# A change to a kernel

A Trainium2 kernel in Tile for eight cores. Each change is traced through the code before it is run; then its result is given, and at the end why.

## The inputs

From the reference program:

~~~python
D_MODEL = 1024
BATCH = 1
SEQ = 256
DEPTH = 2
HEAD_DIM = 64
N_HEADS = D_MODEL // HEAD_DIM
D_MIX = N_HEADS * HEAD_DIM
H_A = N_HEADS // 2
H_B = N_HEADS - H_A
H_C = N_HEADS // 2
H_D = N_HEADS - H_C
D_FF = 256 * ((8 * D_MODEL + 3 * 256 - 1) // (3 * 256))
FFN_RES_WEIGHT = 0.5
Q_BLOCK = 128
MOBA_BLOCK = 256
MOBA_TOPK = 3
MOBA_Q_BLOCK = 64
DILATED_BRANCHES = ((128, 1), (512, 4), (2048, 16))
ROPE_THETA = 10000.0
RMS_EPS = 1e-6
N_EVEN = (DEPTH + 1) // 2
N_ODD = DEPTH // 2
kernel_name = 'hybrid_sb_moba_fox_dilated_macaron'
_drawn_inputs = setup_float32
def setup_float32(seed: int = 0) -> dict:
    key = jax.random.key(0)
    ks = jax.random.split(key, 20)
    def normal(k, shape, scale):
        return jax.random.normal(k, shape, jnp.float32) * scale
    def gain(k, shape):
        return 1.0 + 0.02 * jax.random.normal(k, shape, jnp.float32)
    return {
        'x': normal(ks[0], (BATCH, SEQ, D_MODEL), 1.0),
        'norm_ffn1': gain(ks[1], (DEPTH, D_MODEL)),
        'ffn1_w_gate': normal(ks[2], (DEPTH, D_MODEL, D_FF), D_MODEL ** -0.5),
        'ffn1_w_up': normal(ks[3], (DEPTH, D_MODEL, D_FF), D_MODEL ** -0.5),
        'ffn1_w_down': normal(ks[4], (DEPTH, D_FF, D_MODEL), D_FF ** -0.5),
        'norm_mix': gain(ks[5], (DEPTH, D_MODEL)),
        'w_in_ab': normal(ks[6], (N_EVEN, D_MODEL, 3 * D_MIX), D_MODEL ** -0.5),
        'g_q_b': gain(ks[7], (N_EVEN, HEAD_DIM)),
        'g_k_b': gain(ks[8], (N_EVEN, HEAD_DIM)),
        'w_in_cd': normal(ks[9], (N_ODD, D_MODEL, 3 * D_MIX + H_C), D_MODEL ** -0.5),
        'b_f': normal(ks[10], (N_ODD, H_C), 0.1),
        'g_q_c': gain(ks[11], (N_ODD, HEAD_DIM)),
        'g_k_c': gain(ks[12], (N_ODD, HEAD_DIM)),
        'g_q_d': gain(ks[13], (N_ODD, HEAD_DIM)),
        'g_k_d': gain(ks[14], (N_ODD, HEAD_DIM)),
        'w_out': normal(ks[15], (DEPTH, D_MIX, D_MODEL), D_MIX ** -0.5),
        'norm_ffn2': gain(ks[16], (DEPTH, D_MODEL)),
        'ffn2_w_gate': normal(ks[17], (DEPTH, D_MODEL, D_FF), D_MODEL ** -0.5),
        'ffn2_w_up': normal(ks[18], (DEPTH, D_MODEL, D_FF), D_MODEL ** -0.5),
        'ffn2_w_down': normal(ks[19], (DEPTH, D_FF, D_MODEL), D_FF ** -0.5),
    }
def setup_float32(seed=0):
    import zlib
    import numpy as np
    out = dict(_drawn_inputs(seed))
    spreads = {}
    factors = {'norm_ffn1': 4.433,
     'norm_mix': 3.46,
     'g_q_b': 8.0,
     'g_k_b': 8.0,
     'b_f': 6.388,
     'g_q_c': 21.405,
     'g_k_c': 22.801,
     'g_q_d': 8.0,
     'g_k_d': 8.0,
     'norm_ffn2': 5.673}
    for name, (base, spread) in spreads.items():
        noise = np.random.default_rng([zlib.crc32(name.encode()), seed]).standard_normal(out[name].shape)
        drawn = base * np.exp(spread * noise) if base else spread * noise
        out[name] = __import__('jax').numpy.asarray(drawn.astype(out[name].dtype))
    for name, factor in factors.items():
        out[name] = (out[name] * factor).astype(out[name].dtype)
    return out
def setup_inputs():
    return {k: jnp.asarray(v).astype(jnp.bfloat16) for k, v in setup_float32(0).items()}
~~~

## The kernel

This version passes the check below.

~~~python
import numpy as np
import ml_dtypes
import concourse.bass as bass
from concourse import mybir
ALL = ("core_a", "core_b", "hbm")
BF = mybir.dt.bfloat16
F16 = mybir.dt.float16
F32 = mybir.dt.float32
ACT = mybir.ActivationFunctionType
ALU = mybir.AluOpType
AX = mybir.AxisListType
EPS = 1e-6
NEG = -1.0e30
HSC = 1.0 / 16.0
GROUPS = [list(range(8))]
def input_shard_spec():
    return {
        "ffn1_w_gate": (None, None, ALL),
        "ffn1_w_up": (None, None, ALL),
        "ffn1_w_down": (None, None, ALL),
        "ffn2_w_gate": (None, None, ALL),
        "ffn2_w_up": (None, None, ALL),
        "ffn2_w_down": (None, None, ALL),
        "norm_mix": (None, ALL),
        "norm_ffn2": (None, ALL),
        "w_out": (None, None, ALL),
        "b_f": (None, ALL),
    }
def _tables():
    i = np.arange(128)
    ident = np.eye(128)
    tri = (i[:, None] <= i[None, :]).astype(np.float64)
    causal = np.where(i[None, :] <= i[:, None], 0.0, NEG)
    strict = np.where(i[None, :] < i[:, None], 0.0, NEG)
    def mult(d):
        m = (d <= 128).astype(int) + ((d % 4 == 0) & (d <= 512)) + ((d % 16 == 0) & (d <= 2048))
        return np.where(d >= 0, m, 0)
    d_diag = i[:, None] - i[None, :]
    lm = [np.where(mult(d) > 0, np.log(np.maximum(mult(d), 1)), NEG) for d in (128 + d_diag, d_diag)]
    hi = [m.astype(ml_dtypes.bfloat16).astype(np.float64) for m in lm]
    lo = [np.where(m < -1.0, 0.0, m - h) for m, h in zip(lm, hi)]
    b = np.concatenate([ident, tri, causal, strict, hi[0], hi[1], lo[0], lo[1]], axis=1)
    inv = 1.0 / (10000.0 ** (np.arange(0, 64, 2, dtype=np.float32) / 64))
    ang = np.arange(256, dtype=np.float32)[:, None] * inv[None, :].astype(np.float32)
    cos, sin = np.cos(ang), np.sin(ang)
    cs = np.concatenate([cos, cos, -sin, sin], axis=1).reshape(2, 128, 128).transpose(1, 0, 2)
    return b.astype(ml_dtypes.bfloat16), np.ascontiguousarray(cs.astype(np.float32))
def kernel(tc, ins, outs):
    nc = tc.nc
    btab, cstab = _tables()
    btab_d = nc.inline_tensor(btab, name="btab")
    cs_d = nc.inline_tensor(cstab, name="cstab")
    x_in, out = ins["x"][0], outs[0][0]
    with tc.sbuf_pool(name="cst", bufs=1) as cst, tc.sbuf_pool(name="wp", bufs=3) as wp, \
            tc.sbuf_pool(name="wk", bufs=2) as wk, tc.psum_pool(name="pp", bufs=1) as pp:
        def T(shape, dt, name):
            return cst.tile(shape, dt, name=name)
        def W(shape, dt, name, bufs=2):
            return wk.tile(shape, dt, name=name, bufs=bufs)
        xg = [[T([128, 8, 128], F16, f"xg{i}_{h}") for h in range(2)] for i in range(5)]
        sg = [[T([128, 8, 1], F32, f"sg{i}_{h}") for h in range(2)] for i in range(5)]
        og = [[T([128, 8, 128], F16, f"og{i}_{h}") for h in range(2)] for i in range(2)]
        hg = [[[T([128, 8, 128], F16, f"hg{i}_{h}_{c}") for c in range(3)] for h in range(2)] for i in range(4)]
        yg = [T([128, 8, 128], BF, f"yg{h}") for h in range(2)]
        shared = [t[:] for grp in (xg, sg, og) for pair in grp for t in pair] + [t[:] for t in yg]
        shared += [t[:] for f in hg for pair in f for t in pair]
        nc.scalar.preload_act_table_set("exp_and_others")
        bt = T([128, 8, 128], BF, "bt")
        xr = wp.tile([128, 8, 384], BF, name="wdn")[:].rearrange("p a b -> p (a b)")[:, 0:2048].rearrange("p (h c) -> p h c", h=2)
        xo_r = T([128, 2, 128], BF, "xo_r")
        rows = T([8, 128], BF, "rows")
        rows2 = T([5, 128], BF, "rows2")
        grow = T([1, 385], BF, "grow")
        cs = T([128, 2, 128], F32, "cs")
        nc.scalar.dma_start(out=rows[:], in_=ins["norm_ffn1"][0].rearrange("(r c) -> r c", r=8))
        nc.sync.dma_start(out=xr[:, 0, :], in_=x_in[0:128, :])
        nc.scalar.dma_start(out=bt[:, 0, :], in_=btab_d[:, 0:128])
        nc.sync.dma_start(out=xr[:, 1, :], in_=x_in[128:256, :])
        pid = nc.sync.partition_id()
        nc.scalar.dma_start(out=rows2[1:3, :], in_=ins["norm_mix"][:, :])
        nc.scalar.dma_start(out=rows2[3:5, :], in_=ins["norm_ffn2"][:, :])
        ident = bt[:, 0, :]
        ones_r = T([1, 128], BF, "ones_r")
        nc.vector.memset(ones_r[:], 1.0)
        ones_c = T([128, 1], BF, "ones_c")
        nc.vector.memset(ones_c[:], 1.0 / 1024.0)
        ones_f = T([128, 128], F32, "ones_f")
        nc.vector.memset(ones_f[:], 1.0)
        one_t = T([128, 1], F32, "one_t")
        nc.vector.memset(one_t[:], 1.0)
        mhalf = T([128, 4], F32, "mhalf")
        nc.vector.memset(mhalf[:], -0.5)
        zer = T([128, 256], F32, "zer")
        nc.gpsimd.memset(zer[:], 0.0)
        nge = [T([128, (h + 1) * 128 + 1], F32, f"cum{h}") for h in range(2)]
        qk5 = [T([128, 5, 64], F32, f"qk5{h}") for h in range(2)]
        for h in range(2):
            nc.gpsimd.memset(qk5[h][:, 1, :], 0.0)
            nc.vector.memset(nge[h][:, (h + 1) * 128:(h + 1) * 128 + 1], 1.0)
        ss0 = [T([128, 1], F32, f"ss0_{h}") for h in range(2)]
        loads = []
        free = 15
        def load(out_ap, in_ap):
            ld = nc.sync.dma_start(out=out_ap, in_=in_ap)
            if len(loads) >= free:
                depth = 4
                tc.add_manual_dep(ld.ins, loads[-depth].ins.name,
                                  mybir.DependencyInfo(mybir.DependencyClass.Sync, mybir.DependencyReason.DATA),
                                  reason="pace weight loads")
            loads.append(ld)
        def load_ffn(nm, l):
            gf = wp.tile([128, 16 * 354 + 32], BF, name="wgu")
            g = gf[:, 0:16 * 354].rearrange("p (k s n) -> p k s n", k=8, s=2)
            if (nm, l) == ("ffn1", 1):
                for h in range(2):
                    nc.scalar.activation(g[:, 2 * h:2 * h + 2, :, 0:256], xr[:, h, :].rearrange("p (a b c) -> p a b c", a=2, b=2),
                                         ACT.Square, scale=1.0 / 32.0, accum_out=ss0[h][:])
            d = wp.tile([128, 8, 384], BF, name="wdn")
            nc.vector.memset(g[:, :, :, 352:354], 0.0)
            nc.vector.memset(gf[:, 16 * 354:], 0.0)
            srcs = [ins[f"{nm}_w_{s}"][l].rearrange("(r p) c -> p r c", p=128) for s in ("gate", "up")]
            for k in range(0, 8, 2):
                for s in range(2):
                    load(g[:, k:k + 2, s, 0:352], srcs[s][:, k:k + 2, :])
            dsrc = ins[f"{nm}_w_down"][l].rearrange("(r j) n -> j r n", j=352)
            dm = dsrc[0:336].rearrange("(p c) r n -> p r c n", c=3)
            dv = d[:].rearrange("p r (c n) -> p r c n", c=3)
            for k in range(0, 8, 2):
                load(dv[0:112, k:k + 2], dm[:, k:k + 2])
            load(dv[112:117], dsrc[336:351].rearrange("(p c) r n -> p r c n", c=3))
            load(dv[117:118, :, 0], dsrc[351:352])
            return gf, d
        def load_qkv(l):
            nm, nf = ("w_in_ab", 0) if l == 0 else ("w_in_cd", 1)
            w = cst.tile([128, 8, 384 + nf], BF, name=f"wq{l}")
            src = ins[nm][0].rearrange("(r p) c -> p r c", p=128)
            for t in range(3):
                for s in range(2):
                    col = pid * 64 + (t * 1024 + s * 512)
                    at = (2 * t + s) * 64 + (nf if t == 2 else 0)
                    load(w[:, :, at:at + 64], src[:, :, bass.ds(col, 64)])
            if nf:
                load(w[:, :, 256:257], src[:, :, bass.ds(pid + 3072, 1)])
            return w
        def load_out(l):
            w = cst.tile([128, 8, 128], BF, name=f"wo{l}")
            for s in range(2):
                load(w[s * 64:(s + 1) * 64], ins["w_out"][l][s * 512:(s + 1) * 512, :].rearrange("(r p) c -> p r c", p=64))
            return w
        NB = 5
        junk = pp.tile([128, 512], F32, name="junk", bufs=1)
        def bank(shape, dt):
            n = int(np.prod(shape[1:]))
            t = pp.tile([128, 512 if dt == F32 else 1024], dt, name="bank", bufs=NB)[0:shape[0], 0:n]
            return t.rearrange("p (a b) -> p a b", a=shape[1]) if len(shape) == 3 else t
        w_ffn = {}
        w_ffn[0] = load_ffn("ffn1", 0)
        wq, wo = {}, {}
        nc.sync.dma_start(out=rows2[0:1, :], in_=ins["norm_ffn1"][1:2, bass.ds(pid * 128, 128)])
        nc.sync.dma_start(out=xo_r[:], in_=x_in.rearrange("(h p) c -> p h c", h=2)[:, :, bass.ds(pid * 128, 128)])
        wq[0] = load_qkv(0)
        for n, nm in enumerate(("g_q_b", "g_k_b", "g_q_c", "g_q_d", "g_k_c", "g_k_d")):
            nc.sync.dma_start(out=grow[:, n * 64:(n + 1) * 64], in_=ins[nm][:, :])
        nc.sync.dma_start(out=grow[:, 384:385], in_=ins["b_f"][:, :])
        load(cs[:], cs_d[:, :, :])
        load(bt[:, 1:8, :], btab_d[:, 128:1024].rearrange("p (a c) -> p a c", a=7))
        wo[0] = load_out(0)
        w_ffn[1] = load_ffn("ffn2", 0)
        w_ffn[2] = load_ffn("ffn1", 1)
        wq[1] = load_qkv(1)
        wo[1] = load_out(1)
        class Engine:
            def __init__(self, key, eng):
                self.key, self.eng = key, eng
            def __getattr__(self, op):
                def call(out, *args, **kw):
                    n = int(np.prod(out.shape[1:]))
                    if self.key == "P":
                        us = n * (0.00205 if args[0].dtype == F32 else 0.00053)
                    elif self.key == "V":
                        if op == "reduce_max" or op == "reduce_sum":
                            n = int(np.prod(args[0].shape[1:]))
                        us = (66 + n * (2 if op == "tensor_tensor_scan" else 1)) / 960.0
                    elif self.key == "S":
                        us = 0.12 + n / 1200.0 + (0.1 if "accum_out" in kw else 0.0)
                    else:
                        us = 0.41 if n > 4 else 0.35 + 0.16 * n
                    if self.key == "P":
                        order.keep_warm()
                    order.use(self.key, us)
                    return getattr(self.eng, op)(out, *args, **kw)
                return call
        class Event:
            t = None
        class Order:
            def __init__(self):
                self.free, self.live, self.now, self.used, self.count, self.half = {}, [], 0.0, set(), 0, 0
            def use(self, key, us):
                self.free[key] = max(self.free.get(key, 0.0), self.now) + us
                self.used.add(key)
            def keep_warm(self):
                idle = self.now - self.free.get("P", self.now)
                if idle > 0.2:
                    for _ in range(min(int(idle * FILL / 0.06), 60)):
                        nc.tensor.matmul(junk[:, 0:128], ident, ident, start=True, stop=True)
                    self.free["P"] = self.now
            def done(self):
                return max([self.now] + [self.free[k] for k in self.used]) + (0.12 if self.used else 0.0)
            def start(self, gen, t=None, half=None):
                self.count += 1
                self.live.append([self.done() if t is None else t, self.half if half is None else half, self.count, gen, None, False])
            def set(self, ev, extra=0.0):
                ev.t = self.done() + extra
                return ev
            def pe(self, ev=None):
                return ("P", ev)
            def run(self):
                while self.live:
                    best = None
                    for e in self.live:
                        if e[4] is not None and e[4].t is None:
                            continue
                        t = max(e[0], e[4].t) if e[4] else e[0]
                        key = (max(t, self.free.get("P", 0.0)) if e[5] else t, e[1], e[2])
                        if best is None or key < best[0]:
                            best = (key, t, e)
                    _, t, e = best
                    self.now, self.used, self.half = t, set(), e[1]
                    try:
                        w = next(e[3])
                    except StopIteration:
                        self.live.remove(e)
                        continue
                    e[0] = self.done()
                    e[5] = isinstance(w, tuple)
                    e[4] = w[1] if e[5] else w
        order = Order()
        P, V, S, G = Engine("P", nc.tensor), Engine("V", nc.vector), Engine("S", nc.scalar), Engine("G", nc.gpsimd)
        LAT, FILL = 1.75, 0.75
        gains, gains2 = T([128, 8], F32, "gains"), T([128, 2, 5], F32, "gains2")
        identf = T([128, 128], F32, "identf")
        ident8 = T([128, 128], F32, "ident8")
        xt = [T([128, 8, 128], F16, f"xt{h}") for h in range(2)]
        ev_x, ev_rr0 = [Event(), Event()], [Event(), Event()]
        rr0 = [W([128, 128], F32, "rr") for _ in range(2)]
        xcur = [None, None]
        def first_gains():
            ps = bank([128, 8], BF)
            P.transpose(ps, rows[:], ident[0:8, 0:8])
            yield
            V.tensor_copy(gains[:], ps)
            V.tensor_copy(identf[:], ident)
        def later_gains():
            ps = bank([128, 5], BF)
            P.transpose(ps, rows2[:], ident[0:5, 0:5])
            yield
            V.tensor_copy(gains2[:, 0, :], ps)
            V.tensor_scalar(gains2[:, 1, :], ps, 0.5 / HSC, None, op0=ALU.mult)
            V.tensor_scalar(ident8[:], ident, 2.0 * HSC, None, op0=ALU.mult)
        def prepare(h):
            for q in range(2):
                ps = bank([128, 4, 128], BF)
                for k in range(4):
                    P.transpose(ps[:, k, :], xr[:, h, (q * 4 + k) * 128:(q * 4 + k + 1) * 128], ident)
                yield
                V.tensor_tensor(xt[h][:, q * 4:q * 4 + 4, :], ps,
                                gains[:, q * 4:q * 4 + 4].unsqueeze(2).to_broadcast([128, 4, 128]), op=ALU.mult)
                if q == 0:
                    V.tensor_scalar(ss0[h][:], ss0[h][:], EPS, None, op0=ALU.add)
            order.set(ev_x[h])
            yield
            yield from row_rstd(ss0[h][:], rr0[h], ev_rr0[h])
        trif = T([128, 128], F32, "trif")
        id16 = T([128, 128], F16, "id16")
        nid16 = T([128, 128], F16, "nid16")
        gb = T([128, 385], F32, "gb")
        CG, SG = {}, {}
        ev_own, ev_rope = [Event(), Event()], Event()
        def own_slice(h):
            ps = bank([128, 128], BF)
            P.transpose(ps, xo_r[:, h, :], ident)
            yield
            xcur[h] = T([128, 128], F32, f"x0_{h}")
            S.copy(xcur[h][:], ps)
            order.set(ev_own[h])
        def rope_tables():
            V.tensor_copy(id16[:], ident)
            V.tensor_scalar(nid16[:], ident, -1.0, None, op0=ALU.mult)
            gps = bank([128, 385], F32)
            P.matmul(gps, ones_r[:], grow[:], start=True, stop=True)
            yield
            S.copy(gb[:], gps)
            yield
            V.tensor_scalar(gb[:, 64:128], gb[:, 64:128], 8.0, None, op0=ALU.mult)
            V.tensor_scalar(gb[:, 256:384], gb[:, 256:384], 8.0, None, op0=ALU.mult)
            for l in range(2):
                g = gb[:, 0:128].rearrange("p (j d) -> p j d", j=2) if l == 0 else \
                    gb[:, 128:384].rearrange("p (j s d) -> p j s d", j=2, s=2)[:, :, 1, :]
                ga = g.rearrange("p j (a d) -> p j a d", a=2)
                for h in range(2):
                    yield
                    CG[l, h] = T([128, 2, 64], F32, f"cg{l}{h}")
                    SG[l, h] = T([128, 2, 64], F32, f"sg{l}{h}")
                    V.tensor_tensor(CG[l, h][:], g, cs[:, h, 0:64].unsqueeze(1).to_broadcast([128, 2, 64]), op=ALU.mult)
                    V.tensor_tensor(SG[l, h][:].rearrange("p j (a d) -> p j a d", a=2), ga[:, :, ::-1, :],
                                    cs[:, h, 64:128].rearrange("p (a d) -> p a d", a=2).unsqueeze(1).to_broadcast([128, 2, 2, 32]),
                                    op=ALU.mult)
            order.set(ev_rope)
            S.copy(trif[:], bt[:, 1, :])
        NX = 50
        ET = mybir.EngineType
        with tc.collective(replica_groups=GROUPS, shared_outs=shared, sems=NX) as cc, \
                tc.manual_schedule(engines={ET.PE, ET.Activation, ET.DVE, ET.Pool}):
            used = [0]
            def gather(dst, src, ev=None, pat="R p f -> S p R f"):
                sem = cc.sems[used[0]]
                used[0] += 1
                inc = cc.remote_dma_broadcast_einops(dst, src, remote_sem=sem, repeat=pat)
                cc.wait_inc(sem, inc, acquire=[dst])
                return order.set(ev or Event(), LAT)
            def power(ss, n, name):
                r = W([128, n], F32, name)
                G.tensor_tensor(r[:], ss, mhalf[:, 0:n], op=ALU.pow)
                return r
            def col_ss(sgt):
                ss = W([128, 1], F32, "ss")
                V.reduce_sum(ss[:], sgt[:].rearrange("p r c -> p (r c)"), axis=AX.X)
                return ss
            def row_rstd(ss, rr, ev):
                if isinstance(ss, tuple):
                    yield ss[1]
                    ss = col_ss(ss[0])[:]
                    yield
                pw = power(ss, 1, "pw")
                yield
                diag = W([128, 128], F32, "diag")
                V.tensor_scalar(diag[:], identf[:], pw[:], None, op0=ALU.mult)
                yield order.pe()
                ps = bank([128, 128], F32)
                P.matmul(ps, ones_f[:], diag[:], start=True, stop=True)
                yield
                S.copy(rr[:], ps)
                order.set(ev)
            def send_x(h, i, gcol, ps, c):
                xs = W([128, 128], F16, "xs", 4)
                sq = W([128, 128], BF, "sq")
                V.tensor_scalar(xs[:], ps, gains2[:, 0 if c == 1.0 else 1, gcol:gcol + 1], None, op0=ALU.mult)
                ev_x, ev_s = gather(xg[i][h][:], xs[:]), Event()
                S.activation(sq[:], ps, ACT.Square, scale=c)
                order.start(send_ss(h, i, sq, ps, c, ev_s))
                yield order.pe(ev_x)
                return ev_s
            def send_ss(h, i, sq, px, c, ev):
                yield
                ps = bank([128, 1], F32)
                P.matmul(ps, sq[:], ones_c[:], start=True, stop=True)
                yield
                sx = W([128, 1], F32, "sx", 4)
                V.tensor_scalar(sx[:], ps, EPS / 8.0, None, op0=ALU.add)
                gather(sg[i][h][:], sx[:], ev)
                xn = W([128, 128], F32, "xcur", 4)
                V.tensor_scalar(xn[:], px, c, None, op0=ALU.mult)
                xcur[h] = xn
            tables = {}
            def tail(h, f, c, gu, rr, ev_rr, ev_free, ev_h):
                yield ev_rr
                M = 118
                tu = W([128, 2, 128], F32, "tu", 5)
                th = W([128, 128], F32, "th", 5)
                if c == 2:
                    V.tensor_tensor(tu[0:M, 0, :], gu[0:M, 0, :], rr[0:M], op=ALU.mult)
                else:
                    V.tensor_tensor(tu[0:M], gu[0:M], rr[0:M].unsqueeze(1).to_broadcast([M, 2, 128]), op=ALU.mult)
                order.set(ev_free)
                if f == 3 and (h, c) == (0, 0):
                    yield tables["back"]
                yield
                S.activation(th[0:M], tu[0:M, 0, :], ACT.Tanh, scale=0.5)
                if c == 2:
                    V.tensor_tensor(tu[0:M, 1, :], gu[0:M, 1, :], rr[0:M], op=ALU.mult)
                    if (h, f) == (1, 2):
                        order.set(tables["tanh"])
                yield
                V.scalar_tensor_tensor(th[0:M], th[0:M], 1.0, tu[0:M, 0, :], op0=ALU.add, op1=ALU.mult)
                hs = W([128, 128], F16, "hs", 6)
                V.scalar_tensor_tensor(hs[0:M], th[0:M], 0.5 * HSC, tu[0:M, 1, :], op0=ALU.mult, op1=ALU.mult)
                gather(hg[f][h][c][0:M], hs[0:M], ev_h)
            def ffn(h, f, xt_ap, ss, last=False, kouter=False):
                rr, ev_rr = (rr0[h], ev_rr0[h]) if f == 0 else (W([128, 128], F32, "rr"), Event())
                ev_h, ev_free = [Event() for _ in range(3)], [Event() for _ in range(3)]
                wg, wd = w_ffn[f]
                gus = {}
                def mm(c, s, k, start, stop):
                    if c not in gus:
                        gus[c] = bank([128, 2, 128], F32)
                    P.matmul(gus[c][:, s, :], wg[:, (2 * k + s) * 354 + c:(2 * k + s) * 354 + c + 382:3], xt_ap[:, k, 0:128], start=start, stop=stop)
                def spawn(c):
                    order.start(tail(h, f, c, gus[c], rr, ev_rr, ev_free[c], ev_h[c]))
                if ss is not None:
                    order.start(row_rstd(ss, rr, ev_rr))
                if f == 0:
                    yield ev_x[h]
                if kouter:
                    for k in range(8):
                        for s in range(2):
                            for c in range(3):
                                mm(c, s, k, k == 0 and s == 0, k == 7 and s == 1)
                        yield
                        order.now = max(order.now, 5.7 + 1.1 * ((k + 1) // 2))
                    for c in range(3):
                        spawn(c)
                else:
                    for c in range(3):
                        for s in range(2):
                            for k in range(8):
                                mm(c, s, k, k == 0, k == 7)
                            if s == 1:
                                spawn(c)
                            yield order.pe()
                ps = pp.tile([128, 512], F32, name="y", bufs=2)[:, 0:128]
                if f == 0:
                    yield ev_own[h]
                P.matmul(ps, ident8[:], xcur[h][:], start=True, stop=False)
                for c in range(3):
                    yield order.pe(ev_h[c])
                    n = 118 if c == 0 else 117
                    for r in range(8):
                        wt, ht = wd[0:n, r, c * 128:(c + 1) * 128], hg[f][h][c][0:n, r, :]
                        if last:
                            wt, ht = ht, wt
                        P.matmul(ps, wt, ht, start=False, stop=(r == 7 and c == 2))
                yield
                return ps
            kT, qT, vv, nlf = {}, {}, {}, {}
            def head_scale(l, h, p4, sh, se, rs, ev_c, ev_rs):
                jk = W([128, 64], F32, "jk")
                for t in range(2):
                    S.activation(jk[:], p4[:, t, 1, :], ACT.Square, accum_out=sh[:, t:t + 1])
                yield
                if l == 0:
                    V.tensor_scalar(sh[:], sh[:], se[:], None, op0=ALU.add)
                    yield
                    G.tensor_tensor(rs[:], sh[:], mhalf[:, 0:2], op=ALU.pow)
                else:
                    yield tables["log"]
                    yield ev_c
                    rl = W([128, 4], F32, "rl")
                    S.activation(rl[:], sh[:], ACT.Ln, bias=se[:])
                    S.activation(rs[:], rl[:], ACT.Exp, scale=-0.5)
                order.set(ev_rs)
            def forget_gate(h, qs, rcol, ev_nl):
                fb = W([128, 1], F32, "fb")
                V.scalar_tensor_tensor(fb[:], qs[:, 256:257], rcol[:], gb[:, 384:385], op0=ALU.mult, op1=ALU.add)
                yield
                fa = W([128, 1], F32, "fa")
                S.activation(fa[:], fb[:], ACT.Abs)
                yield tables["log"]
                fe = W([128, 1], F32, "fe")
                S.activation(fe[:], fa[:], ACT.Exp, scale=-1.0)
                fl = W([128, 1], F32, "fl")
                S.activation(fl[:], fe[:], ACT.Ln, bias=one_t[:])
                fm = W([128, 1], F32, "fm")
                V.tensor_scalar(fm[:], fb[:], 0.0, None, op0=ALU.min)
                yield
                nl = T([128, 1], F32, f"nl{h}")
                V.tensor_tensor(nl[:], fl[:], fm[:], op=ALU.subtract)
                nlf[h] = nl
                order.set(ev_nl)
            def switch_table(name, after, ev):
                yield after
                nc.scalar.preload_act_table_set(name)
                order.use("S", 1.3)
                order.set(ev)
            def rotated(l, h, p5, m2, ev):
                G.tensor_tensor(m2[:].rearrange("p t (a d) -> p t a d", a=2), p5[:, :, 1, ::-1, :],
                                SG[l, h][:].rearrange("p t (a d) -> p t a d", a=2), op=ALU.mult)
                order.set(ev)
                yield
            def weights(h, l, s, z, ev_s, ops, done):
                nb = h + 1
                N = nb * 128
                zf = z.rearrange("p b k -> p (b k)")
                e = W([128, nb, 128], F16, f"pe{s}")
                ef = e[:].rearrange("p b k -> p (b k)")
                if l == 0 and s == 0:
                    th = W([128, N], F32, f"sth{h}", 1)
                    S.activation(th[:], zf, ACT.Tanh, scale=0.0625)
                    yield
                    V.tensor_scalar(th[:], th[:], -0.5, 0.5, op0=ALU.mult, op1=ALU.add)
                    cu = nge[h]
                    V.tensor_tensor_scan(cu[:, N - 1::-1], th[:, N - 1::-1], zer[:, 0:N], 1.0, op0=ALU.mult, op1=ALU.add)
                    V.scalar_tensor_tensor(ef, th[:], 1.0, cu[:, 1:N + 1], op0=ALU.subtract, op1=ALU.mult)
                    dg = nid16
                else:
                    nm = W([128, 1], F32, f"nm{s}")
                    V.reduce_max(nm[:], zf, axis=AX.X, negate=True)
                    yield
                    sm = W([128, 1], F32, f"sm{s}")
                    S.activation(ef, zf, ACT.Exp, bias=nm[:], accum_out=sm[:])
                    if (l, h, s) == (1, 1, 0):
                        order.set(tables["exp"])
                    yield
                    rc = W([128, 1], F32, f"rc{s}")
                    V.reciprocal(rc[:], sm[:])
                    dg = W([128, 128], F16, f"dg{s}")
                    V.tensor_scalar(dg[:], id16[:], rc[:], None, op0=ALU.mult)
                yield order.pe()
                pt = bank([128, nb, 128], F32)
                for b in range(nb):
                    P.matmul(pt[:, b, :], e[:, b, :], dg[:], start=(b == 0), stop=True, skip_group_check=True)
                yield
                pT = W([128, nb, 128], F16, f"pT{s}")
                (V.tensor_copy if s else S.copy)(pT[:], pt)
                yield order.pe()
                for b in range(nb):
                    P.matmul(ops[s * 64:s * 64 + 64, :], vv[l, b][:, s * 64:s * 64 + 64], pT[:, b, :], start=(b == 0), stop=(b == nb - 1))
                order.set(done)
            def column_rstd(sgt, ev_s, rcol, se, ev):
                yield ev_s
                ss = col_ss(sgt)
                V.tensor_scalar(se[:], ss[:], 64.0 * EPS, None, op0=ALU.mult)
                yield
                G.tensor_tensor(rcol[:], ss[:], mhalf[:, 0:1], op=ALU.pow)
                order.set(ev)
            def attention(h, l, xgt, sgt, ev_s):
                nf, nb = l, h + 1
                rcol, se, ev_rcol = W([128, 1], F32, "rcol"), W([128, 1], F32, "se"), Event()
                order.start(column_rstd(sgt, ev_s, rcol, se, ev_rcol))
                ps = bank([128, 384 + nf], F32)
                for k in range(8):
                    P.matmul(ps, xgt[:, k, 0:128], wq[l][:, k, :], start=(k == 0), stop=(k == 7))
                yield
                qs = W([128, 385], F32, f"qs{h}", 1)
                S.copy(qs[:, 0:384 + nf], ps)
                yield ev_rcol
                if l == 0:
                    yield ev_rope
                p4 = qs[:, 0:256].rearrange("p (t s d) -> p t s d", t=2, s=2)
                p5 = qs[:, 0:256].rearrange("p (t s a d) -> p t s a d", t=2, s=2, a=2)
                ns = 2 * l + 2
                sh, rs = W([128, ns], F32, f"sh{l}"), W([128, ns], F32, f"rs{l}")
                ev_c, ev_rs, ev_m2, ev_nl = Event(), Event(), Event(), Event()
                m1, m2 = W([128, 2, 2, 64], F32, "m1"), W([128, 2, 64], F32, "m2")
                q5 = qk5[h]
                order.start(head_scale(l, h, p4, sh, se, rs, ev_c, ev_rs))
                order.start(rotated(l, h, p5, m2, ev_m2))
                if l == 1:
                    sq2 = W([128, 2, 64], F32, "sq2")
                    V.tensor_tensor(sq2[:], p4[:, :, 0, :], p4[:, :, 0, :], op=ALU.mult)
                    V.reduce_sum(sh[:, 2:4], sq2[:], axis=AX.X)
                    order.set(ev_c)
                    order.start(forget_gate(h, qs, rcol, ev_nl))
                else:
                    V.tensor_scalar(q5[:, 0:4:3, :], p4[:, :, 0, :], rcol[:], None, op0=ALU.mult)
                V.tensor_tensor(m1[:, :, 1, :], p4[:, :, 1, :], CG[l, h][:], op=ALU.mult)
                if l == 1:
                    gcv = gb[:, 128:384].rearrange("p (t s d) -> p t s d", t=2, s=2)[:, :, 0, :]
                    V.tensor_tensor(m1[:, :, 0, :], p4[:, :, 0, :], gcv, op=ALU.mult)
                v = T([128, 128], F16, f"v{l}{h}")
                vv[l, h] = v
                V.tensor_scalar(v[:], qs[:, 256 + nf:384 + nf], rcol[:], None, op0=ALU.mult)
                yield ev_m2
                V.tensor_tensor(m1[:, :, 1, :], m1[:, :, 1, :], m2[:], op=ALU.add)
                yield ev_rs
                V.tensor_tensor(q5[:, 2:5:2, :], m1[:, :, 1, :], rs[:, 0:2].unsqueeze(2).to_broadcast([128, 2, 64]), op=ALU.mult)
                if l == 1:
                    V.tensor_tensor(q5[:, 0:4:3, :], m1[:, :, 0, :], rs[:, 2:4].unsqueeze(2).to_broadcast([128, 2, 64]), op=ALU.mult)
                yield order.pe()
                pt = bank([128, 3, 128], F32)
                q5f = q5[:].rearrange("p s d -> p (s d)")
                for n, at in enumerate((64, 192, 0)):
                    P.transpose(pt[:, n, :], q5f[:, at:at + 128], identf[:])
                yield
                qkT = W([128, 3, 128], F32, f"qkT{h}", 1)
                S.copy(qkT[:], pt)
                qT, kT[l, h] = (qkT[:, 2, :], qkT[:, 0, :]), qkT[:, 1, :]
                order.used.clear()
                z = [bank([128, nb, 128], F32) for _ in range(2)]
                first = [True, True]
                def mm(s, b, lhs, rhs):
                    P.matmul(z[s][:, b, :], lhs, rhs, start=first[s], stop=True, skip_group_check=True)
                    first[s] = False
                order_s = (0, 1) if l == 0 else (1, 0)
                for s in (1, 0):
                    if l == 1 and s == 1:
                        for b in range(nb):
                            m = 5 if b == h else 4
                            mm(s, b, ident, bt[:, m, :])
                            mm(s, b, ident, bt[:, m + 2, :])
                    else:
                        mm(s, h, ident, bt[:, 3 if l == 0 and s == 0 else 2, :])
                order.used.add("S")
                yield order.pe()
                ops = pp.tile([128, 512], F32, name="y", bufs=2)[:, 0:128]
                done = [Event(), Event()]
                for s in order_s:
                    if l == 1 and s == 0:
                        yield ev_nl
                        for j in range(nb):
                            for b in range(j, nb):
                                mm(0, b, nlf[j][:].to_broadcast([128, 128]), trif[:] if b == j else ones_f[:])
                    for b in range(nb):
                        mm(s, b, qT[s], kT[l, b])
                    order.start(weights(h, l, s, z[s], None, ops, done[s]))
                    yield order.pe()
                yield done[0]
                yield done[1]
                os_ = T([128, 128], F16, f"os{l}{h}")
                S.copy(os_[:], ops)
                yield order.pe(gather(og[l][h][:], os_[:]))
                ps = pp.tile([128, 512], F32, name="y", bufs=2)[:, 0:128]
                P.matmul(ps, identf[:], xcur[h][:], start=True, stop=False)
                for r in range(8):
                    P.matmul(ps, wo[l][:, r, :], og[l][h][:, r, :], start=False, stop=(r == 7))
                yield
                return ps
            def stream(h):
                Y = 0.5 / HSC
                ps = yield from ffn(h, 0, xt[h], None, kouter=(h == 0))
                ev = yield from send_x(h, 0, 1, ps, Y)
                for l in range(2):
                    if l == 1 and h == 0:
                        order.start(switch_table("natural_log_exp_and_others", tables["tanh"], tables["log"]))
                    ps = yield from attention(h, l, xg[3 * l][h], sg[3 * l][h], ev)
                    i = 3 * l + 1
                    ev = yield from send_x(h, i, 3 + l, ps, 1.0)
                    if l == 1:
                        if h == 0:
                            order.start(switch_table("exp_and_others", tables["exp"], tables["back"]))
                        order.start(token_major(h))
                    ps = yield from ffn(h, 2 * l + 1, xg[i][h], (sg[i][h], ev), last=(l == 1))
                    if l == 0:
                        ev = yield from send_x(h, 2, 0, ps, Y)
                        ps = yield from ffn(h, 2, xg[2][h], (sg[2][h], ev))
                        ev = yield from send_x(h, 3, 2, ps, Y)
                ys = T([128, 128], BF, f"ys{h}")
                S.mul(ys[:], ps, Y)
                gather(yg[h][:], ys[:])
                nc.sync.dma_start(out=out[h * 128:(h + 1) * 128, :].rearrange("p (r c) -> p r c", r=8), in_=yg[h][:])
            def token_major(h):
                ps = bank([128, 128], F32)
                P.transpose(ps, xcur[h][:], identf[:])
                yield
                xtok = T([128, 128], F32, f"xtok{h}")
                S.copy(xtok[:], ps)
                xcur[h] = xtok
            for n in ("tanh", "log", "exp", "back"):
                tables[n] = Event()
            order.start(first_gains(), 3.2, 0)
            order.start(prepare(0), 3.4, 0)
            order.start(prepare(1), 4.2, 1)
            order.start(later_gains(), 8.0, 1)
            def last_weights():
                w_ffn[3] = load_ffn("ffn2", 1)
                yield
            order.start(last_weights(), 20.0, 1)
            order.start(stream(0), 5.7, 0)
            order.start(stream(1), 9.2, 1)
            order.start(own_slice(0), 12.0, 0)
            order.start(own_slice(1), 13.0, 1)
            order.start(rope_tables(), 17.0, 1)
            order.run()
~~~

## The check

Each version is built for the chip and then run in the instruction-level simulator with its race detector on. The run must end, and the outputs must be finite and agree with the reference within bounds. A version can fail by a data race, a semaphore race, a deadlock, NaN or inf, wrong values, a read of memory that it has not written, or a refusal by the build. The simulator fills memory that was never written with NaN and refuses most reads of bytes that still belong to an earlier tile. Tile gives a tile its slot at its first write; tiles of one tag take their slots in the order in which the code first writes them, while other ready work may be reordered; a deadlock over slots is found when the kernel is built. The race detector takes semaphore waits and drains, with what follows from them, as order. Queue order serves between TensorE's matmuls and transposes, except in the row-tile case below; on another engine it does not order a compute instruction's write after an earlier compute instruction's read, whatever the distance. It also counts as data races, when nothing orders them, two engines on one PSUM bank and 32-partition quadrant, reads included; two matmuls from different row tiles of one tiling mode into one bank and quadrant; and two Pool instructions in which different Q7 cores both read or both write the same 16 partitions, the cores being counted from each operand's start partition. A wait on an engine's compute instruction covers its earlier compute instructions. Most reads of SBUF or PSUM bytes last written under another tensor's name are refused, padding included.

## Change 1, to the kernel above

~~~diff
--- before.py
+++ after.py
@@ -80,6 +80,8 @@
         nc.scalar.dma_start(out=rows2[1:3, :], in_=ins["norm_mix"][:, :])
         nc.scalar.dma_start(out=rows2[3:5, :], in_=ins["norm_ffn2"][:, :])
         ident = bt[:, 0, :]
+        warm = T([128, 128], BF, "warm")
+        nc.gpsimd.memset(warm[:], 0.0)
         ones_r = T([1, 128], BF, "ones_r")
         nc.vector.memset(ones_r[:], 1.0)
         ones_c = T([128, 1], BF, "ones_c")
@@ -98,38 +100,48 @@
             nc.gpsimd.memset(qk5[h][:, 1, :], 0.0)
             nc.vector.memset(nge[h][:, (h + 1) * 128:(h + 1) * 128 + 1], 1.0)
         ss0 = [T([128, 1], F32, f"ss0_{h}") for h in range(2)]
-        loads = []
-        free = 15
-        def load(out_ap, in_ap):
-            ld = nc.sync.dma_start(out=out_ap, in_=in_ap)
-            if len(loads) >= free:
-                depth = 4
-                tc.add_manual_dep(ld.ins, loads[-depth].ins.name,
-                                  mybir.DependencyInfo(mybir.DependencyClass.Sync, mybir.DependencyReason.DATA),
-                                  reason="pace weight loads")
-            loads.append(ld)
-        def load_ffn(nm, l):
+        todo, last = [], {}
+        def later(key, fn):
+            todo.append((key, fn))
+        def release(n):
+            for i in range(min(n, len(todo))):
+                ld = todo.pop(0)[1]()
+                if i == 0 and "P" in last:
+                    tc.add_manual_dep(ld.ins, last["P"].ins.name,
+                                      mybir.DependencyInfo(mybir.DependencyClass.Sync, mybir.DependencyReason.DATA),
+                                      reason="weight loads keep out of the way of the exchanges")
+        def need(key):
+            while any(k == key for k, _ in todo):
+                release(1)
+        def load(key, out_fn, in_ap):
+            later(key, lambda: nc.sync.dma_start(out=out_fn(), in_=in_ap))
+        def ffn_tiles(f):
             gf = wp.tile([128, 16 * 354 + 32], BF, name="wgu")
             g = gf[:, 0:16 * 354].rearrange("p (k s n) -> p k s n", k=8, s=2)
-            if (nm, l) == ("ffn1", 1):
+            if f == 2:
                 for h in range(2):
                     nc.scalar.activation(g[:, 2 * h:2 * h + 2, :, 0:256], xr[:, h, :].rearrange("p (a b c) -> p a b c", a=2, b=2),
                                          ACT.Square, scale=1.0 / 32.0, accum_out=ss0[h][:])
             d = wp.tile([128, 8, 384], BF, name="wdn")
             nc.vector.memset(g[:, :, :, 352:354], 0.0)
             nc.vector.memset(gf[:, 16 * 354:], 0.0)
+            w_ffn[f] = (gf, d, g, d[:].rearrange("p r (c n) -> p r c n", c=3))
+        def load_ffn(f):
+            nm, l = f"ffn{f % 2 + 1}", f // 2
             srcs = [ins[f"{nm}_w_{s}"][l].rearrange("(r p) c -> p r c", p=128) for s in ("gate", "up")]
             for k in range(0, 8, 2):
                 for s in range(2):
-                    load(g[:, k:k + 2, s, 0:352], srcs[s][:, k:k + 2, :])
+                    def gu_ap(k=k, s=s):
+                        if f not in w_ffn:
+                            ffn_tiles(f)
+                        return w_ffn[f][2][:, k:k + 2, s, 0:352]
+                    load(f"g{f}", gu_ap, srcs[s][:, k:k + 2, :])
             dsrc = ins[f"{nm}_w_down"][l].rearrange("(r j) n -> j r n", j=352)
             dm = dsrc[0:336].rearrange("(p c) r n -> p r c n", c=3)
-            dv = d[:].rearrange("p r (c n) -> p r c n", c=3)
             for k in range(0, 8, 2):
-                load(dv[0:112, k:k + 2], dm[:, k:k + 2])
-            load(dv[112:117], dsrc[336:351].rearrange("(p c) r n -> p r c n", c=3))
-            load(dv[117:118, :, 0], dsrc[351:352])
-            return gf, d
+                load(f"d{f}", lambda k=k: w_ffn[f][3][0:112, k:k + 2], dm[:, k:k + 2])
+            load(f"d{f}", lambda: w_ffn[f][3][112:117], dsrc[336:351].rearrange("(p c) r n -> p r c n", c=3))
+            load(f"d{f}", lambda: w_ffn[f][3][117:118, :, 0], dsrc[351:352])
         def load_qkv(l):
             nm, nf = ("w_in_ab", 0) if l == 0 else ("w_in_cd", 1)
             w = cst.tile([128, 8, 384 + nf], BF, name=f"wq{l}")
@@ -138,14 +150,14 @@
                 for s in range(2):
                     col = pid * 64 + (t * 1024 + s * 512)
                     at = (2 * t + s) * 64 + (nf if t == 2 else 0)
-                    load(w[:, :, at:at + 64], src[:, :, bass.ds(col, 64)])
+                    load(f"q{l}", lambda at=at: w[:, :, at:at + 64], src[:, :, bass.ds(col, 64)])
             if nf:
-                load(w[:, :, 256:257], src[:, :, bass.ds(pid + 3072, 1)])
+                load(f"q{l}", lambda: w[:, :, 256:257], src[:, :, bass.ds(pid + 3072, 1)])
             return w
         def load_out(l):
             w = cst.tile([128, 8, 128], BF, name=f"wo{l}")
             for s in range(2):
-                load(w[s * 64:(s + 1) * 64], ins["w_out"][l][s * 512:(s + 1) * 512, :].rearrange("(r p) c -> p r c", p=64))
+                load(f"o{l}", lambda s=s: w[s * 64:(s + 1) * 64], ins["w_out"][l][s * 512:(s + 1) * 512, :].rearrange("(r p) c -> p r c", p=64))
             return w
         NB = 5
         junk = pp.tile([128, 512], F32, name="junk", bufs=1)
@@ -154,21 +166,27 @@
             t = pp.tile([128, 512 if dt == F32 else 1024], dt, name="bank", bufs=NB)[0:shape[0], 0:n]
             return t.rearrange("p (a b) -> p a b", a=shape[1]) if len(shape) == 3 else t
         w_ffn = {}
-        w_ffn[0] = load_ffn("ffn1", 0)
+        for f in range(3):
+            ffn_tiles(f)
+        load_ffn(0)
         wq, wo = {}, {}
+        release(8)
         nc.sync.dma_start(out=rows2[0:1, :], in_=ins["norm_ffn1"][1:2, bass.ds(pid * 128, 128)])
         nc.sync.dma_start(out=xo_r[:], in_=x_in.rearrange("(h p) c -> p h c", h=2)[:, :, bass.ds(pid * 128, 128)])
+        release(6)
+        for n, nm in enumerate(("g_q_b", "g_k_b", "g_q_c", "g_q_d", "g_k_c", "g_k_d")):
+            nc.scalar.dma_start(out=grow[:, n * 64:(n + 1) * 64], in_=ins[nm][:, :])
+        nc.scalar.dma_start(out=grow[:, 384:385], in_=ins["b_f"][:, :])
+        nc.sync.dma_start(out=cs[:], in_=cs_d[:, :, :])
         wq[0] = load_qkv(0)
-        for n, nm in enumerate(("g_q_b", "g_k_b", "g_q_c", "g_q_d", "g_k_c", "g_k_d")):
-            nc.sync.dma_start(out=grow[:, n * 64:(n + 1) * 64], in_=ins[nm][:, :])
-        nc.sync.dma_start(out=grow[:, 384:385], in_=ins["b_f"][:, :])
-        load(cs[:], cs_d[:, :, :])
-        load(bt[:, 1:8, :], btab_d[:, 128:1024].rearrange("p (a c) -> p a c", a=7))
+        release(2)
+        load("bt", lambda: bt[:, 1:8, :], btab_d[:, 128:1024].rearrange("p (a c) -> p a c", a=7))
         wo[0] = load_out(0)
-        w_ffn[1] = load_ffn("ffn2", 0)
-        w_ffn[2] = load_ffn("ffn1", 1)
+        load_ffn(1)
+        load_ffn(2)
         wq[1] = load_qkv(1)
         wo[1] = load_out(1)
+        load_ffn(3)
         class Engine:
             def __init__(self, key, eng):
                 self.key, self.eng = key, eng
@@ -176,7 +194,7 @@
                 def call(out, *args, **kw):
                     n = int(np.prod(out.shape[1:]))
                     if self.key == "P":
-                        us = n * (0.00205 if args[0].dtype == F32 else 0.00053)
+                        us = n * (0.00105 if args[0].dtype == F32 else 0.00053)
                     elif self.key == "V":
                         if op == "reduce_max" or op == "reduce_sum":
                             n = int(np.prod(args[0].shape[1:]))
@@ -188,13 +206,14 @@
                     if self.key == "P":
                         order.keep_warm()
                     order.use(self.key, us)
-                    return getattr(self.eng, op)(out, *args, **kw)
+                    last[self.key] = getattr(self.eng, op)(out, *args, **kw)
+                    return last[self.key]
                 return call
         class Event:
             t = None
         class Order:
             def __init__(self):
-                self.free, self.live, self.now, self.used, self.count, self.half = {}, [], 0.0, set(), 0, 0
+                self.free, self.live, self.now, self.used, self.count, self.half = {"P": 0.6}, [], 0.0, set(), 0, 0
             def use(self, key, us):
                 self.free[key] = max(self.free.get(key, 0.0), self.now) + us
                 self.used.add(key)
@@ -202,7 +221,7 @@
                 idle = self.now - self.free.get("P", self.now)
                 if idle > 0.2:
                     for _ in range(min(int(idle * FILL / 0.06), 60)):
-                        nc.tensor.matmul(junk[:, 0:128], ident, ident, start=True, stop=True)
+                        nc.tensor.matmul(junk[:, 0:128], warm[:], warm[:], start=True, stop=True)
                     self.free["P"] = self.now
             def done(self):
                 return max([self.now] + [self.free[k] for k in self.used]) + (0.12 if self.used else 0.0)
@@ -306,6 +325,8 @@
                                     cs[:, h, 64:128].rearrange("p (a d) -> p a d", a=2).unsqueeze(1).to_broadcast([128, 2, 2, 32]),
                                     op=ALU.mult)
             order.set(ev_rope)
+            yield
+            need("bt")
             S.copy(trif[:], bt[:, 1, :])
         NX = 50
         ET = mybir.EngineType
@@ -346,6 +367,8 @@
                 sq = W([128, 128], BF, "sq")
                 V.tensor_scalar(xs[:], ps, gains2[:, 0 if c == 1.0 else 1, gcol:gcol + 1], None, op0=ALU.mult)
                 ev_x, ev_s = gather(xg[i][h][:], xs[:]), Event()
+                if i in (1, 2):
+                    release(2)
                 S.activation(sq[:], ps, ACT.Square, scale=c)
                 order.start(send_ss(h, i, sq, ps, c, ev_s))
                 yield order.pe(ev_x)
@@ -385,10 +408,13 @@
                 hs = W([128, 128], F16, "hs", 6)
                 V.scalar_tensor_tensor(hs[0:M], th[0:M], 0.5 * HSC, tu[0:M, 1, :], op0=ALU.mult, op1=ALU.mult)
                 gather(hg[f][h][c][0:M], hs[0:M], ev_h)
+                if c == 2:
+                    release(2 if f == 0 else 3)
             def ffn(h, f, xt_ap, ss, last=False, kouter=False):
                 rr, ev_rr = (rr0[h], ev_rr0[h]) if f == 0 else (W([128, 128], F32, "rr"), Event())
                 ev_h, ev_free = [Event() for _ in range(3)], [Event() for _ in range(3)]
-                wg, wd = w_ffn[f]
+                need(f"g{f}")
+                wg, wd = w_ffn[f][0:2]
                 gus = {}
                 def mm(c, s, k, start, stop):
                     if c not in gus:
@@ -423,6 +449,7 @@
                 P.matmul(ps, ident8[:], xcur[h][:], start=True, stop=False)
                 for c in range(3):
                     yield order.pe(ev_h[c])
+                    need(f"d{f}")
                     n = 118 if c == 0 else 117
                     for r in range(8):
                         wt, ht = wd[0:n, r, c * 128:(c + 1) * 128], hg[f][h][c][0:n, r, :]
@@ -510,7 +537,7 @@
                     P.matmul(pt[:, b, :], e[:, b, :], dg[:], start=(b == 0), stop=True, skip_group_check=True)
                 yield
                 pT = W([128, nb, 128], F16, f"pT{s}")
-                (V.tensor_copy if s else S.copy)(pT[:], pt)
+                S.copy(pT[:], pt)
                 yield order.pe()
                 for b in range(nb):
                     P.matmul(ops[s * 64:s * 64 + 64, :], vv[l, b][:, s * 64:s * 64 + 64], pT[:, b, :], start=(b == 0), stop=(b == nb - 1))
@@ -526,9 +553,12 @@
                 nf, nb = l, h + 1
                 rcol, se, ev_rcol = W([128, 1], F32, "rcol"), W([128, 1], F32, "se"), Event()
                 order.start(column_rstd(sgt, ev_s, rcol, se, ev_rcol))
+                need(f"q{l}")
                 ps = bank([128, 384 + nf], F32)
                 for k in range(8):
                     P.matmul(ps, xgt[:, k, 0:128], wq[l][:, k, :], start=(k == 0), stop=(k == 7))
+                    if k == 0 and h == 1:
+                        release(22 if l == 0 else 20)
                 yield
                 qs = W([128, 385], F32, f"qs{h}", 1)
                 S.copy(qs[:, 0:384 + nf], ps)
@@ -575,6 +605,7 @@
                 S.copy(qkT[:], pt)
                 qT, kT[l, h] = (qkT[:, 2, :], qkT[:, 0, :]), qkT[:, 1, :]
                 order.used.clear()
+                need("bt")
                 z = [bank([128, nb, 128], F32) for _ in range(2)]
                 first = [True, True]
                 def mm(s, b, lhs, rhs):
@@ -609,6 +640,7 @@
                 S.copy(os_[:], ops)
                 yield order.pe(gather(og[l][h][:], os_[:]))
                 ps = pp.tile([128, 512], F32, name="y", bufs=2)[:, 0:128]
+                need(f"o{l}")
                 P.matmul(ps, identf[:], xcur[h][:], start=True, stop=False)
                 for r in range(8):
                     P.matmul(ps, wo[l][:, r, :], og[l][h][:, r, :], start=False, stop=(r == 7))
@@ -649,11 +681,7 @@
             order.start(first_gains(), 3.2, 0)
             order.start(prepare(0), 3.4, 0)
             order.start(prepare(1), 4.2, 1)
-            order.start(later_gains(), 8.0, 1)
-            def last_weights():
-                w_ffn[3] = load_ffn("ffn2", 1)
-                yield
-            order.start(last_weights(), 20.0, 1)
+            order.start(later_gains(), 12.5, 1)
             order.start(stream(0), 5.7, 0)
             order.start(stream(1), 9.2, 1)
             order.start(own_slice(0), 12.0, 0)
~~~

### Trace

1. Hunks in diff order.
 - `warm` [128,128] BF in `cst` (256 B per partition), memset on Pool.
 - `load`, `load_ffn` become a lazy `todo` list with `release`/`need`. `ffn_tiles` makes tags `wgu`/`wdn` (3 slots each) apart from the loads.
 - `load_qkv`, `load_out` queue keyed lambdas.
 - Setup calls reordered; `grow` moves to the ACT queue, `cs` loads directly.
 - `Engine`: fp32 PE cost 0.00105; `last[...]` records instructions.
 - `Order.free` starts at {"P": 0.6}; fillers read `warm`.
 - `rope_tables`: `yield`, `need("bt")` before `trif`.
 - `release` in `send_x`, `tail` and qkv; `need` before g, d, q, bt, o.
 - `pT` always copied by ACT.
 - `later_gains` starts at 12.5 instead of 8.0; `last_weights` is gone.

2. Space. The growth is 256 B against a nearly full SBUF, so bytes are added, with padding to 32 B.
 - `cst` without `warm`: 82240 (shared) + 10792 (setup) + 16400 (wq, wo) + 7756 (gains to gb) + 8712 (x0, CG/SG, v, os, nl, ys, xtok) + 340 padding = 126240.
 - `wp`: 3×11392 + 3×6144 = 52608.
 - `wk`: 32264 large + 1464 small and padding = 33728.
 - Total 212576, with `warm` 212832. The Trainium skill (SBUF) gives about 208 KiB usable, 212992. It fits, by little.

3. Operands. `warm` is written by Pool memset before the collective, legal in SBUF, and read by bf16 matmuls into `junk`. `S.copy(pT[:], pt)` is ACT reading PSUM into SBUF, legal. Closed.

4. Lazy list counts. 14 `g0`/`d0` loads are released by 8 + 6. Then `q0` has 6, two released. Left: q0×4, bt, o0×2, g1×8, d1×6, g2×8, d2×6, q1×7, o1×2, g3×8, d3×6 = 58. Every consumer calls `need` before its read, e.g. `need(f"d{f}")` before the down matmuls. Lambdas bind `k`, `s`, `at` by default arguments. Does the `last=False` parameter of `ffn` hide the dict? Only inside `ffn`; `release` and `call` use the outer name. Closed.

5. Slots. `wdn` order is xr, d0, d1, d2, d3. d2 takes xr's slot: xr's reads are the squares and `prepare`, while d2's loads come after the first `release(22)`, in `attention(1,0)`. g3 and d3 need g0 and d0 free. Can they be popped before half 1's ffn 0 ends? Before `release(22)` only `release(2)` in two tails and the `need` calls of half 0 act, and that 22 occurs after half 1's ffn 0. No slot cycle is found.

6. Manual dependencies. A DMA waits for `last["P"]`, a PE instruction already issued in the code; every DMA that this instruction needs was written before it. No cycle.

7. `later_gains` is the sole writer of `gains2` and `ident8`. `ffn` for f == 0 reads `ident8`:
 `yield ev_own[h]` then `P.matmul(ps, ident8[:], xcur[h][:], start=True, stop=False)`.
No event links this read to `later_gains`; only the model clock of `Order` decides which generator emits first. Question: does the second step of `later_gains` still precede stream 0's resume? The clock is run by hand.

8. Early clock.
 - `prepare(0)` sets `ev_x[0]` to 5.305. `prepare(1)` sets `ev_x[1]` to 6.859, `ev_rr0` 7.235 and 8.413.
 - stream(0), kouter, six matmuls of 0.0678 per k: k=0 at 5.70, P free 6.107; k=1 at 6.227, free 6.634; rstd matmul, free 6.768; k=2 at 6.8, free 7.207; k=3 at 7.327, free 7.734; rstd of half 1, free 7.946; k=4, free 8.353; k=5 at 8.473, free 8.880; k=6 at 9.000, free 9.407.
 - stream(1) at 9.2: first group of 8 matmuls (0.543), free 9.950, next at 10.070.
 - stream(0) k=7 at 9.527, free 10.357. It resumes at 10.477, spawns three tails and waits on `ev_own[0]`.
 - stream(1) group 2, free 10.900; group 3 at 11.020, free 11.562; group 4 at 11.682, free 12.225, next at 12.345.

9. The ACT queue, since `ev_own` depends on it: tanh of tails (0,c0), (0,c1), (0,c2), (1,c0) end at 11.159, 11.494, 11.721, 12.032. Tail (1,c1) is held by its vector step until 13.555, so it does not use ACT before.

10. The decisive stretch.
 - `own_slice(0)` at 12.0: transpose behind group 4, P free 12.293, resume 12.413.
 - stream(1) group 5 at 12.345: P free 12.888.
 - `own_slice(0)` at 12.413: `S.copy` 0.227, S free 12.640, so `ev_own[0]` = 12.760.
 - `later_gains` at 12.5: its 5-column transpose queues behind group 5, free 12.890; `done()` makes its resume 13.010.
 - stream(0) has key max(10.477, 12.760) = 12.760, below 13.010. It is picked first.

 Stream 0 therefore emits the matmul on `ident8` at 12.760, before `V.tensor_scalar(ident8[:], ident, 2.0 * HSC, ...)` at 13.010.

11. Could another wait save it? Plain `yield ev_own[h]` gives an `Event`, so e[5] is false and the PE-free term does not raise the key. `ev_own[0].t` is fixed at 12.760. The margin is 0.25, more than rounding here. With the old start of 8.0 the writes came near 8.5, far ahead. Tile derives RAW edges from accesses already emitted, so this read has no producer; the tile has not even received a slot by a first write.

12. Remaining places. `gains2` is read in `send_x`, after `ev_h` near 14, hence after 13.010: no fault there. The new `trif` read follows `need("bt")`. `grow` and `cs` are written before `rope_tables` at 17.

13. Weighing. Lazy loads, slots and space close. The order of `later_gains` against stream 0 does not: the first down projection of half 0 reads `ident8` with no write before it in emitted order, on every run, since the emission is deterministic. Nothing earlier fails. The forecast is a read of never-written memory.

Verdict before the run: it reads memory that it has not written, or goes out of bounds (chance of passing: 8 in 100).

### Result

The version read memory that it had not written, or went out of bounds.

~~~text
concourse.bass_interp.WorkerFailure: Worker process crashed during simulation: 1 (exit code 1), 2 (exit code 1), 3 (exit code 1), 4 (exit code 1), 5 (exit code 1), 6 (exit code 1), 7 (exit code 1), 8 (exit code 1)
Worker 1 raised RuntimeError: Attempt to read data for sbuf tensor ident8_244 (id: 89) accessed memory that's uninitialized
(The other workers' errors are in this exception's `raised`, and on stderr.)
~~~

## Trying a fix

Steps 7 to 10 found this fault: `ident8_244` is the tile that stream 0 reads at 12.760, before `later_gains`, moved from 8.0 to 12.5, writes it at 13.010. A repair can tie that read to the write. An `Event` keeps the late start and also covers `gains2`.

~~~diff
--- before.py
+++ after.py
@@ -262,4 +262,5 @@
         xt = [T([128, 8, 128], F16, f"xt{h}") for h in range(2)]
         ev_x, ev_rr0 = [Event(), Event()], [Event(), Event()]
+        ev_late = Event()
         rr0 = [W([128, 128], F32, "rr") for _ in range(2)]
         xcur = [None, None]
@@ -277,4 +278,5 @@
             V.tensor_scalar(gains2[:, 1, :], ps, 0.5 / HSC, None, op0=ALU.mult)
             V.tensor_scalar(ident8[:], ident, 2.0 * HSC, None, op0=ALU.mult)
+            order.set(ev_late)
         def prepare(h):
             for q in range(2):
@@ -447,4 +449,5 @@
                 if f == 0:
                     yield ev_own[h]
+                    yield ev_late
                 P.matmul(ps, ident8[:], xcur[h][:], start=True, stop=False)
                 for c in range(3):
~~~

Neither stream can emit its first `ident8` matmul until the event is set, after all three vector writes are in the code. `send_x` follows that matmul, so `gains2` is covered too. The event has an unconditional setter, so `Order.run` cannot stall on it, and no bytes are added. The shifted emission order and the lazy loads, including the memsets of `ffn_tiles(3)`, could still show a hidden fault; by count they come after the first `ffn`. Chance of passing: 83 in 100.

The patched version passed the check.

The run confirms that the order of events alone was missing; the patched version was not run on a chip. The patch cures the fault and keeps the late start and the lazy loads. It gives up the freedom to emit stream 0's matmul on `ident8` at 12.760; the down matmuls after it wait for `ev_h` in any case. Another place to mend: `gains` and `identf`, written by `first_gains`, have no event before their reads in `prepare` and `row_rstd`. Only the clock orders those.

## Why change 1 failed

A dependency is tracked only from accesses already emitted, and the host-side clock of `Order` decides which generator emits first. Before the change only the early start of `later_gains` protected the read; no event did. With `yield ev_late` the order is a rule, since `Order.run` skips a generator whose event has no time. A chip would be harmed: TensorE would take whatever bytes lie in the tile, making the residual term wrong.

The trace in hindsight. The forecast was right, by the real cause. Steps 7 and 10 decided it, and both hold.

The first result shows that the build got past the tight space total of step 2. The patched version keeps the 58 queued loads and passes, which settles steps 4 to 6 for the simulator. The trace named no second fault, and none showed. Step 12 lets `gains2` pass by the clock; in the patched version the event orders that read as well.

To carry over. When a change moves the start time or cost figures of a generator in a host-side scheduler, list each tile it writes and find an event that makes every first reader wait; where there is none, run the clock by hand to see which is emitted first.
